# A change to a kernel

A Trainium2 kernel in Tile for eight cores. Each change is traced through the code before it is run; then its result is given, and at the end why.

## The reference

~~~python
import jax, jax.numpy as jnp
from jax import lax
import numpy as np
D_MODEL = 1024
BATCH = 1
SEQ = 2048
DEPTH = 1
CHUNK = 64
D_MIX = D_MODEL
HEAD_DIM = 64
N_HEADS_A = 8
N_HEADS_B = 8
D_A = N_HEADS_A * HEAD_DIM
D_B = N_HEADS_B * HEAD_DIM
SG_BLOCK = 128
Q_BLOCK = 128
D_FF = 2816
CONV_W = 3
EPS = 1e-6
D_IN = 2 * D_A + 3 * D_B + N_HEADS_B
kernel_name = "hymba_gmlp_fox_convffn"
def rms_norm(x, g):
    xf = x.astype(jnp.float32)
    y = xf * lax.rsqrt(jnp.mean(xf * xf, axis=-1, keepdims=True) + EPS)
    return (y * g.astype(jnp.float32)).astype(x.dtype)
def spatial_gating(u, v, ln_g, w_s, b_s):
    B, S, _ = u.shape
    n = S // SG_BLOCK
    v = v.reshape(B, n, SG_BLOCK, N_HEADS_A, HEAD_DIM)
    vf = v.astype(jnp.float32)
    mu = jnp.mean(vf, axis=-1, keepdims=True)
    var = jnp.mean(jnp.square(vf - mu), axis=-1, keepdims=True)
    vn = ((vf - mu) * lax.rsqrt(var + EPS) * ln_g.astype(jnp.float32)).astype(u.dtype)
    pos_chunk = jnp.arange(SG_BLOCK) // CHUNK
    mask = pos_chunk[:, None] >= pos_chunk[None, :]
    w = jnp.where(mask[None], w_s, 0).astype(u.dtype)
    mixed = jnp.einsum('hts,bnshd->bnthd', w, vn) + b_s.T.astype(u.dtype)[None, None, :, :, None]
    out = u.reshape(B, n, SG_BLOCK, N_HEADS_A, HEAD_DIM) * mixed
    return out.reshape(B, S, D_A)
def forgetting_attention(q, k, v, f_logit):
    B, S, H, Dh = q.shape
    n = S // Q_BLOCK
    scale = Dh ** -0.5
    c = jnp.cumsum(jax.nn.log_sigmoid(f_logit.astype(jnp.float32)), axis=1)
    c = c.transpose(0, 2, 1)
    qb = q.reshape(B, n, Q_BLOCK, H, Dh).transpose(1, 0, 3, 2, 4)
    cb = c.reshape(B, H, n, Q_BLOCK).transpose(2, 0, 1, 3)
    kpos = jnp.arange(S)
    def block(args):
        i, qi, ci = args
        s = jnp.einsum('bhtd,bshd->bhts', qi, k, preferred_element_type=jnp.float32) * scale
        s = s + ci[..., :, None] - c[:, :, None, :]
        qpos = i * Q_BLOCK + jnp.arange(Q_BLOCK)
        s = jnp.where(kpos[None, :] <= qpos[:, None], s, -jnp.inf)
        p = jax.nn.softmax(s, axis=-1)
        return jnp.einsum('bhts,bshd->bthd', p.astype(v.dtype), v)
    out = lax.map(block, (jnp.arange(n), qb, cb))
    return out.transpose(1, 0, 2, 3, 4).reshape(B, S, H * Dh)
def conv_ffn(h, w_up, w_conv, b_conv, w_down):
    a = h @ w_up
    C = a.shape[-1]
    a = lax.conv_general_dilated(
        a, w_conv[:, None, :].astype(a.dtype), window_strides=(1,),
        padding=[(CONV_W - 1, 0)], dimension_numbers=('NWC', 'WIO', 'NWC'),
        feature_group_count=C) + b_conv.astype(a.dtype)
    g, val = jnp.split(a, 2, axis=-1)
    return (jax.nn.silu(g) * val) @ w_down
def setup_float32(seed: int = 0) -> dict:
    key = jax.random.key(0)
    ks = jax.random.split(key, 14)
    L = DEPTH
    nrm = jax.random.normal
    return {
        "x": nrm(ks[0], (BATCH, SEQ, D_MODEL), jnp.float32),
        "norm_mix_g": 1.0 + 0.02 * nrm(ks[1], (L, D_MODEL), jnp.float32),
        "w_in": nrm(ks[2], (L, D_MODEL, D_IN), jnp.float32) * D_MODEL ** -0.5,
        "f_bias": 3.0 + 0.5 * nrm(ks[3], (L, N_HEADS_B), jnp.float32),
        "sg_ln_g": 1.0 + 0.02 * nrm(ks[4], (L, N_HEADS_A, HEAD_DIM), jnp.float32),
        "sg_w": nrm(ks[5], (L, N_HEADS_A, SG_BLOCK, SG_BLOCK), jnp.float32) * SG_BLOCK ** -0.5,
        "sg_b": 1.0 + 0.1 * nrm(ks[6], (L, N_HEADS_A, SG_BLOCK), jnp.float32),
        "w_out": nrm(ks[7], (L, D_MIX, D_MODEL), jnp.float32) * D_MIX ** -0.5,
        "norm_ffn_g": 1.0 + 0.02 * nrm(ks[8], (L, D_MODEL), jnp.float32),
        "w_up": nrm(ks[9], (L, D_MODEL, 2 * D_FF), jnp.float32) * D_MODEL ** -0.5,
        "w_conv": nrm(ks[10], (L, CONV_W, 2 * D_FF), jnp.float32) * CONV_W ** -0.5,
        "b_conv": 0.02 * nrm(ks[11], (L, 2 * D_FF), jnp.float32),
        "w_down": nrm(ks[12], (L, D_FF, D_MODEL), jnp.float32) * D_FF ** -0.5,
        "norm_final_g": 1.0 + 0.02 * nrm(ks[13], (D_MODEL,), jnp.float32),
    }
def reference_float32(x, norm_mix_g, w_in, f_bias, sg_ln_g, sg_w, sg_b, w_out,
              norm_ffn_g, w_up, w_conv, b_conv, w_down, norm_final_g):
    B, S, _ = x.shape
    for l in range(DEPTH):
        h = rms_norm(x, norm_mix_g[l])
        z = h @ w_in[l]
        o = 0
        u_a = jax.nn.gelu(z[..., o:o + D_A], approximate=False); o += D_A
        v_a = jax.nn.gelu(z[..., o:o + D_A], approximate=False); o += D_A
        q_b = z[..., o:o + D_B].reshape(B, S, N_HEADS_B, HEAD_DIM); o += D_B
        k_b = z[..., o:o + D_B].reshape(B, S, N_HEADS_B, HEAD_DIM); o += D_B
        v_b = z[..., o:o + D_B].reshape(B, S, N_HEADS_B, HEAD_DIM); o += D_B
        f_logit = z[..., o:o + N_HEADS_B] + f_bias[l].astype(z.dtype)
        out_a = spatial_gating(u_a, v_a, sg_ln_g[l], sg_w[l], sg_b[l])
        out_b = forgetting_attention(q_b, k_b, v_b, f_logit)
        x = x + jnp.concatenate([out_a, out_b], axis=-1) @ w_out[l]
        x = x + conv_ffn(rms_norm(x, norm_ffn_g[l]), w_up[l], w_conv[l], b_conv[l], w_down[l])
    return rms_norm(x, norm_final_g)
_drawn_inputs = setup_float32
def setup_float32(seed=0):
    import zlib
    import numpy as np
    out = dict(_drawn_inputs(seed))
    spreads = {}
    factors = {'norm_mix_g': 3.347,
     'sg_ln_g': 7.966,
     'norm_ffn_g': 12.255,
     'b_conv': 24.799,
     'norm_final_g': 20.645,
     'sg_b': 2.865}
    for name, (base, spread) in spreads.items():
        noise = np.random.default_rng([zlib.crc32(name.encode()), seed]).standard_normal(out[name].shape)
        drawn = base * np.exp(spread * noise) if base else spread * noise
        out[name] = __import__('jax').numpy.asarray(drawn.astype(out[name].dtype))
    for name, factor in factors.items():
        out[name] = (out[name] * factor).astype(out[name].dtype)
    return out
def setup_inputs():
    return {k: jnp.asarray(v).astype(jnp.bfloat16) for k, v in setup_float32(0).items()}
def reference(**inputs):
    out = reference_float32(**{k: v.astype(jnp.float32) for k, v in inputs.items()})
    return jax.tree.map(lambda v: v.astype(jnp.bfloat16), out)
~~~

## The kernel

This version passes the check below. Parts that the changes do not touch are left out, as marked.

~~~python
import numpy as np
import concourse.bass as bass
from concourse import mybir
from concourse.kernels.custom_comms.operand import get_peer_info
from concourse.libnrt import PhysicalAddress, logical_to_physical_core_id
BF = mybir.dt.bfloat16
F32 = mybir.dt.float32
AF = mybir.ActivationFunctionType
ALU = mybir.AluOpType
AX = mybir.AxisListType
NEG = -1.0e30
EPS = 1e-6
# ... lines 13 to 20 left out
def _kernel(tc, ins, outs):
    nc = tc.nc
    out = outs[0]
    V, S, P, T = nc.vector, nc.scalar, nc.gpsimd, nc.tensor
    SYNC = mybir.DependencyInfo(mybir.DependencyClass.Sync, mybir.DependencyReason.DATA)
    def gate(dma, on):
        tc.add_manual_dep(dma.ins, on.ins.name, SYNC, reason="pace the weight loads")
# ... lines 28 to 30 left out
    big = big_cm.__enter__()
    WO, LATE, X2 = 45056, 45056 + 16384, 45056 + 16384 + 24576
    xs = cpool.tile([128, 2, 1024], BF, name="xs")
    ident = cpool.tile([128, 128], BF, name="ident")
# ... lines 35 to 41 left out
    prm_a = cpool.tile([128, 24], F32, name="prm_a")
    prm_b = cpool.tile([128, 88], F32, name="prm_b")
    prm_c = cpool.tile([128, 88], F32, name="prm_c")
# ... lines 45 to 47 left out
    hm = [[cpool.tile([128, 4, 130], BF, name=f"hm{m}{h}") for h in range(2)] for m in range(2)]
    halo_s = cpool.tile([128, 16], BF, name="halo_s")
    halo_r = cpool.tile([128, 9, 16], BF, name="halo_r")
    w_vf = big.tile([128, 8, 520], BF, name="w_vf", offset=0)
    w_qk = [big.tile([128, 8, 512], BF, name=f"w_qk{w}", offset=8320 + 8192 * w) for w in range(2)]
    w_ua = [big.tile([128, 8, 512], BF, name=f"w_ua{w}", offset=8320 + 16384 + 8192 * w) for w in range(2)]
    PT = [big.tile([128, n * 512], BF, name=f"PT{n}", offset=o) for n, o in ((8, 0), (7, 8192), (6, 15360), (5, 21504))]
    w_dn = [big.tile([128, 2, 1024], BF, name=f"w_dn{c}", offset=4096 * c) for c in range(11)]
# ... lines 56 to 58 left out
    nc.scalar.dma_start(out=prm_in_a[0:8, :], in_=r8(ins["norm_mix_g"][0]))
    nc.scalar.dma_start(out=fb[:], in_=ins["f_bias"][0].partition_broadcast(128))
    for m in range(2):
        nc.sync.dma_start(out=xs[:, m, :], in_=ins["x"][0, m * 128:(m + 1) * 128, :])
    w_in = ins["w_in"][0].rearrange("(k p) c -> p k c", p=128)
    nc.sync.dma_start(out=w_vf[:], in_=w_in[:, :, 2048:2568])
    for w in range(2):
        nc.sync.dma_start(out=w_qk[w][:], in_=w_in[:, :, 1024 + 512 * w:1536 + 512 * w])
    for w in (1, 0):
# ... lines 68 to 81 stand in the diff
        def ps_t(name, dt=F32):
            return bank(7, name, dt)
        prm_in_b = sp.tile([88, 128], BF, name="prm_in_b")
        prm_in_c = sp.tile([88, 128], BF, name="prm_in_c")
# ... lines 86 to 89 left out
        lng = big.tile([128, 512], BF, name="lng", offset=LATE + 20544)
        sgw = big.tile([128, 8, 128], BF, name="sgw", offset=LATE + 21568)
        S.preload_act_table_set("natural_log_exp_and_others")
# ... lines 93 to 101 left out
        P.dma_start(out=sel[:], in_=nc.inline_tensor(sel_np, name="sel_tab")[:, :])
        P.affine_select(out=ident[:], in_=ones[:], pattern=[[-1, 128]], compare_op=ALU.is_equal, fill=0.0, base=0,
                        channel_multiplier=1)
        P.affine_select(out=negtri[:], in_=negone[:], pattern=[[1, 128]], compare_op=ALU.is_ge, fill=0.0, base=0,
                        channel_multiplier=-1)
        wps0 = ps_t("warm_ps")
        def warm_up(n):
            for _ in range(n):
                T.matmul(wps0[:, 0:512], lhsT=warm[:, 0:128], rhs=warm[:], start=True, stop=True)
        warm_up(9)
        nc.sync.dma_start(out=lng[:], in_=ins["sg_ln_g"][0].rearrange("h d -> (h d)").partition_broadcast(128))
        nc.sync.dma_start(out=prm_in_b[0:44, :], in_=r8(ins["w_conv"][0, 0]))
        nc.sync.dma_start(out=prm_in_b[44:88, :], in_=r8(ins["w_conv"][0, 1]))
        nc.sync.dma_start(out=prm_in_c[0:44, :], in_=r8(ins["w_conv"][0, 2]))
        nc.sync.dma_start(out=prm_in_c[44:88, :], in_=r8(ins["b_conv"][0]))
        qT = big.tile([128, 2048], BF, name="qT", offset=LATE)
        kT = big.tile([128, 2048], BF, name="kT", offset=LATE + 4096)
        vr = big.tile([128, 16, 65], BF, name="vr", offset=LATE + 8192)
        q_snd = big.tile([64, 8, 256], BF, name="q_snd", offset=LATE + 10272)
        k_snd = big.tile([64, 8, 256], BF, name="k_snd", offset=LATE + 14368)
        c_snd = sp.tile([24, 256], BF, name="c_snd")
        v_snd = big.tile([128, 8, 2, 65], BF, name="v_snd", offset=LATE + 18464)
        pair = lambda x: float(np.array([x * 0x10001], np.uint32).view(np.float32)[0])
        one2, mone2 = pair(0x3F80), pair(0xBF80)
# ... lines 126 to 132 stand in the diff
        V.memset(mhalf[:], -0.5)
        V.memset(halo_r[:, 0, :], 0.0)
        P.affine_select(out=mask_ts[:], in_=zeros[:], pattern=[[-1, 128]], compare_op=ALU.is_ge, fill=NEG, base=0,
                        channel_multiplier=1)
        P.affine_select(out=mask_st[:], in_=zeros[:], pattern=[[1, 128]], compare_op=ALU.is_ge, fill=NEG, base=0,
                        channel_multiplier=-1)
        P.dma_start(out=sgw[:], in_=ins["sg_w"][0].rearrange("h t s -> t h s"))
        P.dma_start(out=prm_in_a[8:16, :], in_=r8(ins["norm_ffn_g"][0]))
        P.dma_start(out=prm_in_a[16:24, :], in_=ins["sg_b"][0])
# ... lines 142 to 146 left out
        tpa = ps_1("tpa", BF)
        T.transpose(tpa[:, 0:8], prm_in_a[0:8, :], ident[0:8, 0:8])
        S.activation(out=junk[:], in_=xs[:, 0, :], func=AF.Square, accum_out=ss[:, 0:1])
        V.tensor_tensor_reduce(out=xn[:, 1, :], in0=xs[:, 1, :], in1=xs[:, 1, :], scale=1.0, scalar=0.0, op0=ALU.mult,
                               op1=ALU.add, accum_out=ss[:, 1:2])
        S.activation(out=rs[:], in_=ss[:], func=AF.Ln, bias=eps[:], scale=1.0 / 1024)
        S.activation(out=rs[:], in_=rs[:], func=AF.Exp, scale=-0.5)
        warm_up(2)
        tps = []
        for m in range(2):
            V.tensor_scalar(out=xn[:, m, :], in0=xs[:, m, :], scalar1=rs[:, m:m + 1], scalar2=None, op0=ALU.mult)
# ... lines 158 to 162 left out
        V.tensor_copy(out=prm_a[:, 0:8], in_=tpa[:, 0:8])
# ... lines 164 to 184 left out
        V.tensor_tensor(out=fa[:], in0=fps[:, 0:16].rearrange("p (m h) -> p m h", m=2),
                        in1=fb[:].unsqueeze(1).to_broadcast([128, 2, 8]), op=ALU.add)
        S.activation(out=fe[:], in_=fa[:], func=AF.Abs)
        S.activation(out=fe[:], in_=fe[:], func=AF.Exp, scale=-1.0)
        S.activation(out=fe[:], in_=fe[:], func=AF.Ln, bias=1.0)
        V.scalar_tensor_tensor(out=ls[:], in0=fa[:], scalar=0.0, in1=fe[:], op0=ALU.min, op1=ALU.subtract)
# ... lines 191 to 213 left out
        for w, snd in ((0, q_snd), (1, k_snd)):
            scl = 0.125 if w == 0 else 1.0
            for cp in range(2):
                ps = ps_1("qkps")
                for c in range(2):
                    for k in range(8):
                        T.matmul(ps[:, c * 256:(c + 1) * 256],
                                 lhsT=w_qk[w][:, k, (2 * cp + c) * 128:(2 * cp + c + 1) * 128],
                                 rhs=hT[:, k, :], start=(k == 0), stop=(k == 7))
                for e in range(2):
                    src = ps[64 * e:64 * e + 64, :].rearrange("p (c t) -> p c t", c=2)
                    dst = snd[:, 4 * e + 2 * cp:4 * e + 2 * cp + 2, :]
                    if cp == 0:
                        S.activation(out=dst, in_=src, func=AF.Copy, scale=scl)
                    else:
                        V.tensor_scalar(out=dst, in0=src, scalar1=scl, scalar2=None, op0=ALU.mult)
                if w == 0 and cp == 0:
                    decay()
        with tc.collective(replica_groups=GROUPS, shared_outs=[qT[0:64, :], kT[0:64, :], kT[67:70, :], vr[:]], sems=3) as cc:
            s_c, s_qk, s_v = cc.sems
            n_c = cc.remote_dma_broadcast_einops(
                kT[67:70, :].rearrange("p (r t) -> p r t", r=8), c_snd[:], remote_sem=s_c, rearrange="R (S a) t -> S a R t")
            nv = cc.remote_dma_broadcast_einops(
                vr[:].rearrange("p (r m) d -> p r (m d)", r=8), v_snd[:].rearrange("p s m d -> p s (m d)"),
                remote_sem=s_v, rearrange="R p S f -> S p R f")
            n = cc.remote_dma_broadcast_einops(
                qT[0:64, :].rearrange("p (r t) -> p r t", r=8), q_snd[:], remote_sem=s_qk, rearrange="R p S f -> S p R f")
            n += cc.remote_dma_broadcast_einops(
                kT[0:64, :].rearrange("p (r t) -> p r t", r=8), k_snd[:], remote_sem=s_qk, rearrange="R p S f -> S p R f")
# ... lines 243 to 250 stand in the diff
        vn = sp.tile([128, 2, 512], BF, name="vn")
        ua_ps = {}
        def ua(half, dst, m, k0=0, k1=8):
            if k0 == 0:
                ua_ps[half, m] = ps_2("uaps")
            ps = ua_ps[half, m]
            for k in range(k0, k1):
                T.matmul(ps[:, 0:512], lhsT=hT[:, k, m * 128:(m + 1) * 128], rhs=w_ua[half][:, k, :],
                         start=(k == 0), stop=(k == 7))
            if k1 == 8:
                S.activation(out=dst[:, m, :], in_=ps[:, 0:512], func=AF.Gelu)
        hv = lambda t: t[:].rearrange("p m (h d) -> p (m h) d", d=64)
        mu = sp.tile([128, 16], F32, name="mu")
        var = sp.tile([128, 16], F32, name="var")
        wT = sp.tile([128, 8, 128], BF, name="wT")
        pre = sp.tile([128, 8], F32, name="pre")
# ... lines 267 to 272 left out
        P.memset(pre[:], 0.0)
        P.memset(selr[64:70, :], 1.0)
        P.memset(selr[64:67, :], 0.0)
        def offsets():
            V.tensor_copy(out=tot[64:70, :], in_=kT[64:70, :].rearrange("p (r t) -> p r t", r=8)[:, :, 255])
            V.tensor_tensor_scan(out=pre[64:70, 1:8], data0=ones[64:70, 0:7], data1=tot[64:70, 0:7], initial=0.0,
                                 op0=ALU.mult, op1=ALU.add)
            ops = ps_1("ops")
            T.matmul(ops[:, 0:8], lhsT=selr[64:70, :], rhs=pre[64:70, :], start=True, stop=True)
            r3 = slice(64, 67)
            V.tensor_copy(out=oh[r3, :], in_=ops[r3, 0:8])
            V.scalar_tensor_tensor(out=o1[r3, :], in0=oh[r3, :], scalar=sel[r3, 0:1], in1=ops[r3, 0:8], op0=ALU.mult, op1=ALU.add)
            V.tensor_copy(out=om[r3, :], in_=o1[r3, :])
            for e in range(2):
                V.scalar_tensor_tensor(out=ol2[r3, :, e], in0=om[r3, :], scalar=sel[r3, 1:2], in1=o1[r3, :],
# ... lines 288 to 302 stand in the diff
        def sg_gain(x):
# ... lines 304 to 329 stand in the diff
        def p1_chunk(g, i, b0, b1):
            if g not in pm_of:
                pm_of[g] = sp.tile([128, 2, 4], F32, name="pm", tag="pm", bufs=3)
            ps = ps_1("p1")
            n = (b1 - b0) * 128
            diag = b1 == i + 1
            T.matmul(ps[:, 0:n], lhsT=qT[:, i * 128:(i + 1) * 128], rhs=kT[:, b0 * 128:b1 * 128], start=True, stop=not diag)
            if diag:
                T.matmul(ps[:, n - 128:n], lhsT=ident[:], rhs=mask_ts[:], start=False, stop=True)
# ... lines 339 to 355 stand in the diff
            ps = p2_of[g, c]
            pt = PT[(7 - g) % 4]
            q0 = g * 256
            n = 512 * h
            for b in range(4 * c + 2 * h, 4 * c + 2 * h + 2):
                diag = b >= 2 * g
                w = 128 if b == 2 * g + 1 else 256
                T.matmul(ps[:, n:n + w], lhsT=kT[:, b * 128:(b + 1) * 128], rhs=qT[:, q0 + 256 - w:q0 + 256],
                         start=True, stop=not diag)
                if diag:
                    T.matmul(ps[:, n:n + 128], lhsT=ident[:], rhs=mask_st[:], start=False, stop=True)
                n += w
            if h == 1 or 4 * c + 2 == 2 * g + 2:
# ... lines 369 to 379 stand in the diff
                o0 = b * 256 + (il * 128 if b < 2 * g + 1 else 0)
                T.matmul(ov[:, il * 65:il * 65 + 65], lhsT=pt[:, o0:o0 + 128], rhs=vr[:, b, :], start=(b == 0), stop=(b == i))
        def pv_rec(g):
            rec_of[g] = sp.tile([128, 2], F32, name="rec", tag="rec", bufs=2)
            V.reciprocal(out=rec_of[g][:], in_=ov_of[g][:, 0:130].rearrange("p (i d) -> p i d", i=2)[:, :, 64])
        def pv_norm(g):
            if g > 3:
                for il in range(2):
                    S.activation(out=o_snd[:, 2 * g + il, :], in_=ov_of[g][:, il * 65:il * 65 + 64], func=AF.Copy,
                                 scale=rec_of[g][:, il:il + 1])
            else:
                V.tensor_tensor(out=o_snd[:, 2 * g:2 * g + 2, :],
                                in0=ov_of[g][:, 0:130].rearrange("p (i d) -> p i d", i=2)[:, :, 0:64],
                                in1=rec_of[g][:].unsqueeze(2).to_broadcast([128, 2, 64]), op=ALU.mult)
        def attention(extra):
            p1 = [(g, i, b0, min(b0 + 4, i + 1)) for g in range(7, -1, -1) for i in (2 * g, 2 * g + 1) for b0 in range(0, i + 1, 4)]
            p2 = [(g, c, h) for g in range(7, -1, -1) for c in range((2 * g + 5) // 4) for h in range(2) if 4 * c + 2 * h < 2 * g + 2]
            pv = [(g, il, b0, min(b0 + 4, 2 * g + il + 1)) for g in range(7, -1, -1) for il in range(2)
                  for b0 in range(0, 2 * g + il + 1, 4)]
            pe = dve = act = pool = 0.0
            a_free, b_free = [0.0, 0.0, 0.0], [0.0, 0.0]
            ready_q, ready_p, normed, ov_at, later = {}, {}, {8: 0.0}, {}, []
            left = lambda lst, g: sum(1 for x in lst if x[0] == g)
# ... lines 403 to 409 stand in the diff
                    cand.append((min(a_free) + hop, 1))
                if p2:
                    g, c, h = p2[0]
                    if h:
                        t = 0.0
                    elif g in ready_q and (g > 3 or not left(pv, g + 4)):
                        t = max(ready_q[g], min(b_free) + hop)
                    else:
                        t = INF
# ... lines 419 to 434 stand in the diff
                    k = min(now)
# ... lines 436 to 450 stand in the diff
                    g, i, b0, b1 = p1.pop(0)
                    n = (b1 - b0) * 128
                    pe += n * 0.52 + (66 if b1 == i + 1 else 0)
                    x = a_free.index(min(a_free))
                    dve = max(dve, pe + hop) + 67 + 1.042 * n
                    a_free[x] = dve
                    p1_chunk(g, i, b0, b1)
# ... lines 458 to 464 stand in the diff
                            mixed.append(x)
# ... lines 466 to 481 stand in the diff
                        dve += tv
                elif k == 3:
                    g, c, h = p2.pop(0)
                    if h == 0:
                        bx = b_free.index(min(b_free))
                        b_free[bx] = INF
                    n = p2_half(g, c, h)
                    pe += (2 * 133) if 4 * c + 2 * h < 2 * g else 4 * 66 + 66
                    if n:
                        act = max(act, pe + hop) + 52 + n / 1.2
                        b_free[bx] = act
                    if not left(p2, g):
# ... lines 494 to 502 stand in the diff
                        def rec(t, g=g):
                            nonlocal dve
                            pv_rec(g)
                            dve = max(dve, t) + 77
                            later.append((dve + hop, lambda t, g=g: norm(t, g)))
                        def norm(t, g):
                            nonlocal act, dve
                            pv_norm(g)
                            if g > 3:
                                act = max(act, t) + 400
# ... lines 513 to 527 stand in the diff
        wps = {}
        def proj(m, nn, k0, k1):
            c = slice(nn * 512, nn * 512 + 512)
# ... lines 531 to 541 stand in the diff
                T.matmul(mx[:, h * 128:(h + 1) * 128], lhsT=wT[:, 4 * hh + h, :],
                         rhs=vn[:, :, 64 * (4 * hh + h):64 * (4 * hh + h) + 64], start=True, stop=True)
            for h4 in range(4):
                h = 4 * hh + h4
                V.scalar_tensor_tensor(
                    out=outa[:, :, 64 * h:64 * h + 64], in0=mx[:, h4 * 128:(h4 + 1) * 128].rearrange("p (m d) -> p m d", m=2),
                    scalar=prm_a[:, 16 + h:17 + h], in1=u[:, :, 64 * h:64 * h + 64], op0=ALU.add, op1=ALU.mult)
        def sg_out():
            tp = ps_1("tpo", BF)
            for m in range(2):
                for k in range(4):
                    T.transpose(tp[:, m * 512 + k * 128:m * 512 + (k + 1) * 128], outa[:, m, k * 128:(k + 1) * 128], ident[:])
            for m in range(2):
                V.tensor_copy(out=mix_s[:, m].rearrange("p k t -> p (k t)"), in_=tp[:, m * 512:m * 512 + 512])
        def ex(f, pe_cost, dve_cost):
            f()
            return pe_cost, dve_cost
        def u_part(x):
            ua(0, u, x // 4, 2 * (x % 4), 2 * (x % 4) + 2)
# ... lines 561 to 575 stand in the diff
        up_g = ins["w_up"][0].rearrange("(k p) (a c) -> p k a c", p=128, a=2)
        dn = ins["w_down"][0].rearrange("(j p) c -> p j c", p=128)
        wo = ins["w_out"][0].rearrange("(k p) c -> p k c", p=128)
        early = [(w_out[:, 2 * h:2 * h + 2, :], wo[:, 2 * h:2 * h + 2, :]) for h in range(2)]
        wb = ins["w_out"][0, 512:1024, :].rearrange("(j s e d) c -> e s d j c", s=2, e=2, d=64)
# ... lines 581 to 585 left out
        def load_early():
            total = sum(cst for cst, _ in reduces)
            acc, marks = 0, []
            for cst, r in reduces:
                marks.append((acc / total, r))
                acc += cst
# ... lines 592 to 598 stand in the diff
        with tc.collective(replica_groups=GROUPS, shared_outs=[o_rcv[:]], sems=1) as cc:
            (s_o,) = cc.sems
            n = cc.remote_dma_broadcast_einops(
                o_rcv[:], o_snd[:].rearrange("p (s m) d -> p s m d", s=8), remote_sem=s_o, rearrange="R p S m d -> S p m R d")
# ... lines 603 to 609 stand in the diff
            if nn == 0:
                P.tensor_scalar(out=ss2[m][0][:], in0=ss2[m][0][:], scalar1=EPS, scalar2=None, op0=ALU.add)
            else:
# ... lines 613 to 619 stand in the diff
                tph[m, h] = bank(((5, 6), (2, 7))[m][h], "tph", BF)
# ... lines 621 to 632 stand in the diff
                T.transpose(tpo[m][:, k * 128:(k + 1) * 128], o_rcv[:, m, 2 * k:2 * k + 2, :].rearrange("p r d -> p (r d)"), ident[:])
        arrive = V.tensor_copy(out=mix_o[1][:].rearrange("p k t -> p (k t)"), in_=tpo[1][:, 0:512])
        S.copy(out=mix_o[0][:].rearrange("p k t -> p (k t)"), in_=tpo[0][:, 0:512])
        for m in (1, 0):
            for nn in range(2):
                proj(m, nn, 4, 8)
# ... lines 639 to 641 left out
        normed(1)
# ... lines 643 to 645 left out
        normed(0)
        for h in range(2):
            P.tensor_copy(out=halo_s[:, 8 * h:8 * h + 8].rearrange("p (k t) -> p k t", k=4), in_=hm[1][h][:, :, 128:130])
        with tc.collective(replica_groups=GROUPS, shared_outs=[halo_r[:]], sems=1) as cc:
            (s_h,) = cc.sems
            n = cc.remote_dma_broadcast_einops(halo_r[:, 1:9, :], halo_s[:], remote_sem=s_h, repeat="R p f -> S p R f")
            cc.wait_inc(s_h, n, acquire=[halo_r[:]])
        dns = [(w_dn[c][:], dn[:, 2 * c:2 * c + 2, :]) for c in range(11)]
        nc.sync.dma_start(out=gfin[:], in_=ins["norm_final_g"][:].partition_broadcast(128))
# ... lines 655 to 658 left out
        for li, (dst, src) in enumerate(late):
            d = nc.sync.dma_start(out=dst, in_=src)
# ... lines 661 to 664 left out
    def to_first(cc, pieces):
        for arm in tc.SwitchCoreId([mybir.EngineType.Pool]):
# ... lines 667 to 669 left out
            if rank:
                info = get_peer_info(arm.pa, core(0))
                for sem, dst, src in pieces:
                    cc.remote_dma(dst[:, rank - 1, :], src, remote_sem=sem, pid=info.peer_pid,
                                  routing_id=info.peer_routing_id, dma_engine_mask=info.peer_dma_mask)
            else:
                total = sum(bin(get_peer_info(core(r), core(0)).peer_dma_mask).count("1") for r in range(1, 8))
                cc.wait_entry_barrier(synchronizes=[dst for _, dst, _ in pieces])
                for sem, dst, _ in pieces:
                    cc.wait_inc(sem, total, acquire=[dst])
    with tc.sbuf_pool(name="ffn", bufs=1, reuse_waits="tile") as fp:
        accs = {}
        ups_n = [0]
        acts = {}
        def up_mm(ps, m, j, a, c0, c1):
# ... lines 685 to 692 stand in the diff
                ups_n[0] += 1
                pss.append(ps)
                for lo in ([0] if between is None else [2]):
                    up_mm(ps, m, j, a, lo, 130)
            if between is not None:
                between()
                for a in range(2):
                    up_mm(pss[a], m, j, a, 0, 2)
            for a in range(2):
                ps = pss[a]
                c = a * NJ + j
                y = fp.tile([128, 128], F32, name=f"y{a}", tag=f"y{a}", bufs=3)
                S.activation(out=y[:], in_=ps[:, 2:130], func=AF.Identity, bias=prm_c[:, 44 + c:45 + c], scale=prm_c[:, c:c + 1])
                V.scalar_tensor_tensor(out=y[:], in0=ps[:, 1:129], scalar=prm_b[:, 44 + c:45 + c], in1=y[:],
                                       op0=ALU.mult, op1=ALU.add)
                z = fp.tile([128, 128], BF if a else F32, name=f"z{a}", tag=f"z{a}", bufs=3)
                V.scalar_tensor_tensor(out=z[:], in0=ps[:, 0:128], scalar=prm_b[:, c:c + 1], in1=y[:], op0=ALU.mult, op1=ALU.add)
                zs.append(z)
            return zs
        def gate_up(m, j, zs):
            sg = fp.tile([128, 128], BF, name="sg", tag="sg", bufs=3)
            S.activation(out=sg[:], in_=zs[0][:], func=AF.Silu)
            at = fp.tile([128, 128], BF, name="at", tag="at", bufs=9)
            P.tensor_tensor(out=at[:], in0=sg[:], in1=zs[1][:], op=ALU.mult)
            acts[m, j] = at
# ... lines 718 to 723 left out
        def finish(m):
# ... lines 725 to 734 left out
            def add(i):
# ... lines 736 to 742 left out
            def scale():
# ... lines 744 to 746 left out
            def mul(i):
# ... lines 748 to 751 left out
                else:
                    V.scalar_tensor_tensor(out=y[:, q(i)], in0=x3[:, q(i)], scalar=sm[:, 0:1], in1=gfin[:, q(i)],
                                           op0=ALU.mult, op1=ALU.mult)
# ... lines 755 to 769 left out
            if last:
                return [f(add, 0), f(square, 0), f(gain, 0, 1), f(bias, 0), f(add, 1), f(square, 1), scale, f(mul, 0, 2, 1, 3), send]
            pcs = [f(add, 0)] + [lambda i=i: (add(i), square(i - 1), gain(i - 1)) for i in range(1, 4)]
            return pcs + [lambda: (square(3), gain(3), bias(0)), scale] + [f(mul, i) for i in range(4)] + [send]
        def halo():
            for h in range(2):
                V.tensor_copy(out=hm[0][h][:, :, 0:2],
                              in_=halo_r[:, :, 8 * h:8 * h + 8].rearrange("p r f -> p r f")[:, bass.ds(pid, 1), :].rearrange("p r (k t) -> p (r k) t", k=4))
# ... lines 778 to 785 stand in the diff
        fcc_cm = tc.collective(replica_groups=GROUPS, shared_outs=[o_last[:], o_first[:]], sems=5)
# ... lines 787 to 801 stand in the diff
                done = True
# ... lines 803 to 808 stand in the diff
        for f in finish(0):
            f()
        fcc_cm.__exit__(None, None, None)
# ... lines 812 to 814 left out
~~~

## The check

Each version is built for the chip and then run in the instruction-level simulator with its race detector on. The run must end, and the outputs must be finite and agree with the reference within bounds. A version can fail by a data race, a semaphore race, a deadlock, NaN or inf, wrong values, a read of memory that it has not written, or a refusal by the build. The simulator fills memory that was never written with NaN and refuses most reads of bytes that still belong to an earlier tile. Tile gives a tile its slot at its first write; tiles of one tag take their slots in the order in which the code first writes them, while other ready work may be reordered; a deadlock over slots is found when the kernel is built.

## Change 1, to the kernel above

~~~diff
--- before.py
+++ after.py
@@ -68,14 +68,14 @@
         nc.sync.dma_start(out=w_ua[w][:], in_=w_in[:, :, 512 * w:512 * w + 512])
     pp_cm = tc.psum_pool(name="ps", bufs=1)
     pp = pp_cm.__enter__()
-    turn = {"n": 0, "A": 0, "B": 0}
+    turn = {"n": 0, "A": 0, "B": 0, "mod": 3}
     def bank(b, name, dt=F32, n=1):
         turn["n"] += 1
         return pp.tile([128, (512 if dt == F32 else 1024) * n], dt, name=f"{name}_{turn['n']}", offset=2048 * b)
     with tc.sbuf_pool(name="st1", bufs=1) as sp:
         def ps_1(name, dt=F32):
             turn["A"] += 1
-            return bank((turn["A"] - 1) % 3, name, dt)
+            return bank((turn["A"] - 1) % turn["mod"], name, dt)
         def ps_2(name, dt=F32):
             turn["B"] += 1
             return bank(3 + 2 * ((turn["B"] - 1) % 2), name, dt, 2)
@@ -126,7 +126,7 @@
         P.memset(kT[64:128, :].bitcast(F32), 0.0)
         P.memset(qT[64:128, :].bitcast(F32), 0.0)
         P.memset(qT[64:70, :].bitcast(F32), one2)
-        P.memset(kT[96:98, :].bitcast(F32), mone2)
+        P.memset(kT[96:97, :].bitcast(F32), mone2)
         P.memset(v_snd[:, :, :, 64:65], 1.0)
         zeros = sp.tile([128, 128], BF, name="zeros")
         V.memset(zeros[:], 0.0)
@@ -243,8 +243,8 @@
             cc.wait_inc(s_c, n_c, acquire=[kT[67:70, :]])
             cc.wait_inc(s_qk, n, acquire=[qT[0:64, :], kT[0:64, :]])
             cc.wait_inc(s_v, nv, acquire=[vr[:]])
-        nm3 = sp.tile([128, 16, 32], BF, name="nm3")
-        P.memset(nm3[:], 0.0)
+        nmz = sp.tile([128, 16, 98], BF, name="nmz")
+        P.memset(nmz[:].rearrange("p i c -> p (i c)").bitcast(F32), 0.0)
         u = sp.tile([128, 2, 512], BF, name="u")
         va = big.tile([128, 2, 512], F32, name="va", offset=X2)
         cen = big.tile([128, 2, 512], F32, name="cen", offset=X2 + 4096)
@@ -288,15 +288,19 @@
                                        op0=ALU.mult, op1=ALU.add)
             V.tensor_copy(out=kT[r3, :].bitcast(F32).rearrange("p (r t) -> p r t", r=8),
                           in_=ol2[r3].rearrange("p r e -> p (r e)").bitcast(F32).unsqueeze(2).to_broadcast([3, 8, 128]))
-        def sg_mu(m):
-            V.tensor_reduce(out=mu[:, 8 * m:8 * m + 8], in_=hv(va)[:, 8 * m:8 * m + 8, :], axis=AX.X, op=ALU.add)
+        part = big.tile([128, 16, 32], F32, name="part", offset=33792)
+        def head_sums(dst):
+            src, w = hv(va), 32
+            while w > 1:
+                P.tensor_tensor(out=part[:, :, 0:w], in0=src[:, :, 0:w], in1=src[:, :, w:2 * w], op=ALU.add)
+                src, w = part, w // 2
+            P.tensor_tensor(out=dst[:], in0=part[:, :, 0], in1=part[:, :, 1], op=ALU.add)
         ua(1, va, 0)
         offsets()
         ua(1, va, 1)
-        sg_mu(0)
         def sg_cen():
-            sg_mu(1)
-            V.tensor_scalar(out=mu[:], in0=mu[:], scalar1=1.0 / 64, scalar2=None, op0=ALU.mult)
+            head_sums(mu)
+            P.tensor_scalar(out=mu[:], in0=mu[:], scalar1=1.0 / 64, scalar2=None, op0=ALU.mult)
             P.tensor_tensor(out=hv(cen), in0=hv(va), in1=mu[:].unsqueeze(2).to_broadcast([128, 16, 64]), op=ALU.subtract)
         def sg_sq():
             S.activation(out=va[:], in_=cen[:], func=AF.Square)
@@ -304,26 +308,25 @@
             m, c = x // 2, slice(256 * (x % 2), 256 * (x % 2) + 256)
             P.tensor_tensor(out=cen[:, m, c], in0=cen[:, m, c], in1=lng[:, c], op=ALU.mult)
         def sg_var():
-            V.tensor_reduce(out=var[:], in_=hv(va), axis=AX.X, op=ALU.add)
+            head_sums(var)
         def sg_vn():
             S.activation(out=var[:], in_=var[:], func=AF.Ln, bias=eps[:], scale=1.0 / 64)
             S.activation(out=var[:], in_=var[:], func=AF.Exp, scale=-0.5)
-        def sg_vn2():
-            V.tensor_tensor(out=hv(vn), in0=hv(cen), in1=var[:].unsqueeze(2).to_broadcast([128, 16, 64]), op=ALU.mult)
+            P.tensor_tensor(out=hv(vn), in0=hv(cen), in1=var[:].unsqueeze(2).to_broadcast([128, 16, 64]), op=ALU.mult)
         def sg_wT():
             tpw = ps_1("tpw", BF)
             for h in range(8):
                 T.transpose(tpw[:, h * 128:(h + 1) * 128], sgw[:, h, :], ident[:])
-            V.tensor_copy(out=wT[:].rearrange("p h t -> p (h t)"), in_=tpw[:])
+            S.copy(out=wT[:].rearrange("p h t -> p (h t)"), in_=tpw[:])
             P.memset(wT[64:128, :, 0:64], 0.0)
         def conv_prm():
             tpb = ps_1("tpb", BF)
             T.transpose(tpb[:, 0:88], prm_in_b[:], ident[0:88, 0:88])
             T.transpose(tpb[:, 128:216], prm_in_c[:], ident[0:88, 0:88])
             T.transpose(tpb[:, 256:280], prm_in_a[:], ident[0:24, 0:24])
-            V.tensor_copy(out=prm_a[:, 8:24], in_=tpb[:, 264:280])
-            V.tensor_copy(out=prm_b[:], in_=tpb[:, 0:88])
-            V.tensor_copy(out=prm_c[:], in_=tpb[:, 128:216])
+            S.copy(out=prm_a[:, 8:24], in_=tpb[:, 264:280])
+            S.copy(out=prm_b[:], in_=tpb[:, 0:88])
+            S.copy(out=prm_c[:], in_=tpb[:, 128:216])
         o_snd = sp.tile([128, 16, 64], BF, name="o_snd")
         reduces = []
         pm_of, ov_of, rec_of, p2_of = {}, {}, {}, {}
@@ -339,17 +342,12 @@
             r = V.tensor_reduce(out=pm_of[g][:, i % 2, b0 // 4:b0 // 4 + 1], in_=ps[:, 0:n], axis=AX.X, op=ALU.max)
             reduces.append((n, r))
         def p1_max(g):
-            nc_ = g // 2 + 1
-            nm = sp.tile([128, 2], F32, name="nm", tag="nm", bufs=2)
-            V.tensor_reduce(out=nm[:], in_=pm_of[g][:, :, 0:nc_], axis=AX.X, op=ALU.max)
-            P.tensor_copy(out=nm3[:, 2 * g:2 * g + 2, 0], in_=nm[:])
-            P.tensor_tensor(out=nm3[:, 2 * g:2 * g + 2, 1], in0=nm[:], in1=nm3[:, 2 * g:2 * g + 2, 0], op=ALU.subtract)
+            V.tensor_reduce(out=nmz[:, 2 * g:2 * g + 2, 96], in_=pm_of[g][:, :, 0:g // 2 + 1], axis=AX.X, op=ALU.max)
         def rowmax(g):
-            tr = sp.tile([128, 2, 32], BF, name="tr", tag="tr", bufs=2)
-            V.transpose(out=tr[:], in_=nm3[:, 2 * g:2 * g + 2, :])
-            rows = qT[96:98, g * 256:(g + 1) * 256].rearrange("p (i q r) -> p i q r", i=2, q=4)
-            for q in range(4):
-                P.tensor_copy(out=rows[:, :, q, :], in_=tr[32 * q:32 * q + 2, :, :])
+            tr = ps_1("tr")
+            for il in range(2):
+                T.matmul(tr[0:97, il * 128:il * 128 + 128], lhsT=nmz[:, 2 * g + il, 0:97], rhs=ident[:], start=True, stop=True)
+            S.copy(out=qT[96:97, g * 256:(g + 1) * 256], in_=tr[96:97, 0:256])
         def p2_half(g, c, h):
             if h == 0:
                 p2_of[g, c] = ps_2("p2")
@@ -369,11 +367,13 @@
                 S.activation(out=pt[:, c * 1024:c * 1024 + n], in_=ps[:, 0:n], func=AF.Exp)
                 return n
             return 0
-        in_t = lambda g: g > 3 or g == 1
+        in_t = lambda g: g > 3 or g in (0, 2)
         def pv_part(g, il, b0, b1):
             pt = PT[(7 - g) % 4]
             if g not in ov_of:
-                ov_of[g] = ps_t("ov") if in_t(g) else ps_1("ov") if g else bank(2, "ov")
+                ov_of[g] = bank(7 if in_t(g) else 2, "ov")
+                if g == 3:
+                    turn["mod"] = 2
             ov = ov_of[g]
             i = 2 * g + il
             for b in range(b0, b1):
@@ -403,7 +403,7 @@
             hop = 110
             INF = 1e12
             mixed = []
-            done_pre = False
+            fill = extra["fill"]
             while p1 or p2 or pv:
                 cand = []
                 if p1:
@@ -419,16 +419,14 @@
                     cand.append((t, 3))
                 if pv:
                     g = pv[0][0]
-                    if g not in ready_p or (not in_t(g) and g not in ov_at and p1):
+                    if g not in ready_p or (g <= 3 and p1):
                         t = INF
-                    elif g == 1:
-                        t = max(ready_p[g], normed[4])
-                    elif g == 0:
-                        t = max(ready_p[g], a_free[2] + hop if g not in ov_at else 0.0)
-                    elif g <= 3:
-                        t = max(ready_p[g], min(a_free) + hop if g not in ov_at else 0.0)
+                    elif g > 3:
+                        t = max(ready_p[g], normed[g + 1]) if g + 1 in normed else INF
                     else:
-                        t = max(ready_p[g], normed[g + 1]) if g in ready_p and g + 1 in normed else INF
+                        t = max([ready_p[g]] + [normed[x] for x in (g + 2,) if x in normed and x < 8]) if g == 3 or g + 2 in normed else INF
+                        if g == 3 and g not in ov_at:
+                            t = max(t, a_free[2] + hop)
                     cand.append((t, 2))
                 now = [k for t, k in cand if t <= pe]
                 if now:
@@ -436,15 +434,15 @@
                 else:
                     t, k = min(cand + [(x[0], 9) for x in later])
                     assert t < INF
-                    pe = max(pe, t)
+                    pe0, pe = pe, max(pe, t)
                 for it in sorted([x for x in later if x[0] <= pe], key=lambda x: x[0]):
                     later.remove(it)
                     it[1](it[0])
-                if not done_pre and not p1 and not p2 and len(mixed) == 3 and (2 in ov_at or not left(pv, 2)):
-                    done_pre = True
-                    extra["pre"]()
-                    pe += 2640
-                    continue
+                if not now and len(mixed) == 3 and fill and turn["mod"] == 2:
+                    while fill and pe0 + 263 <= t + 100:
+                        fill.pop(0)()
+                        pe0 += 263
+                    pe = max(pe, pe0)
                 if k == 9:
                     continue
                 if k == 1:
@@ -458,7 +456,7 @@
                     lf = left(p1, g)
                     if not lf:
                         p1_max(g)
-                        dve += 210
+                        dve += 80
                         def mix(t, x):
                             nonlocal pe, dve
                             extra["mix", x]()
@@ -466,16 +464,17 @@
                             pe = max(pe, t) + (270 if x < 2 else 540)
                             dve = max(dve, pe + hop) + (1100 if x < 2 else 700)
                         def move(t, g=g):
-                            nonlocal dve
+                            nonlocal pe, act
                             rowmax(g)
-                            dve = max(dve, t) + 140
-                            ready_q[g] = dve + 950
+                            pe = max(pe, t) + 132
+                            x = a_free.index(min(a_free))
+                            act = max(act, pe + hop) + 264
+                            a_free[x] = act
+                            ready_q[g] = act + hop
                             if g == 0:
-                                dve += 1200
-                                extra["vn"]()
                                 for x in range(3):
-                                    later.append((dve + 300 + 1200 * x, lambda t, x=x: mix(t, x)))
-                        later.append((dve + 550, move))
+                                    later.append((dve + 100 + 1200 * x, lambda t, x=x: mix(t, x)))
+                        later.append((dve + hop, move))
                     if (g, lf) in extra:
                         tp, tv = extra[g, lf]()
                         pe += tp
@@ -494,9 +493,9 @@
                         ready_p[g] = act + hop
                 else:
                     g, il, b0, b1 = pv.pop(0)
-                    if not in_t(g) and g not in ov_at:
-                        ov_at[g] = a_free.index(min(a_free)) if g else 2
-                        a_free[ov_at[g]] = INF
+                    if g == 3:
+                        ov_at[g] = 2
+                        a_free[2] = INF
                     pv_part(g, il, b0, b1)
                     pe += (b1 - b0) * 34
                     if not left(pv, g):
@@ -513,15 +512,14 @@
                                 normed[g] = act + hop
                             else:
                                 dve = max(dve, t) + 210
-                                if g != 1:
-                                    a_free[ov_at[g]] = dve
+                                normed[g] = dve + hop
                         later.append((pe + hop, rec))
             while later:
                 it = min(later, key=lambda x: x[0])
                 later.remove(it)
                 it[1](it[0])
-            if not done_pre:
-                extra["pre"]()
+            for f in fill:
+                f()
         outa = sp.tile([128, 2, 512], BF, name="outa")
         mix_s = sp.tile([128, 2, 4, 128], BF, name="mix_s")
         mix_o = [sp.tile([128, 4, 128], BF, name=f"mix_o{m}") for m in range(2)]
@@ -531,11 +529,14 @@
             for k in range(k0, k1):
                 T.matmul(wps[m, nn][:], lhsT=mix_s[:, m, k, :] if k < 4 else mix_o[m][:, k - 4, :], rhs=w_out[:, k, c],
                          start=False, stop=(k == 7))
-        def pre(m):
-            for nn in range(2):
+        def pre(m, nn, k):
+            if k < 0:
+                if (m, nn) == (1, 0):
+                    load_early()
                 wps[m, nn] = bank((3, 0)[m] + nn, "wps")
                 T.matmul(wps[m, nn][:], lhsT=ident[:], rhs=xs[:, m, nn * 512:nn * 512 + 512], start=True, stop=False)
-                proj(m, nn, 0, 4)
+            else:
+                proj(m, nn, k, k + 1)
         def sg_mix(hh):
             mx = ps_1("mx")
             for h in range(4):
@@ -561,15 +562,14 @@
             if x == 7:
                 S.preload_act_table_set("natural_log_exp_and_others")
         extra = {(7, 7 - x): lambda x=x: ex(lambda: u_part(x), 530, 0) for x in range(8)}
-        extra[7, 6] = lambda: (sg_cen(), ex(lambda: u_part(1), 530, 700))[1]
-        extra[7, 1] = lambda: (sg_sq(), ex(lambda: u_part(6), 530, 0))[1]
-        for x, at in enumerate(((6, 6), (6, 2), (5, 4), (5, 0))):
+        sg_cen()
+        extra[6, 5] = lambda: ex(sg_sq, 0, 0)
+        for x, at in enumerate(((6, 6), (6, 4), (6, 3), (6, 2))):
             extra[at] = lambda x=x: ex(lambda: sg_gain(x), 0, 0)
-        extra[5, 2] = lambda: ex(sg_wT, 530, 600)
-        extra[4, 2] = lambda: ex(conv_prm, 150, 400)
-        extra[3, 2] = lambda: ex(sg_var, 0, 1200)
-        extra[2, 1] = lambda: ex(sg_vn, 0, 0)
-        extra["vn"] = sg_vn2
+        extra[5, 4] = lambda: ex(sg_wT, 530, 0)
+        extra[4, 2] = lambda: ex(conv_prm, 150, 0)
+        extra[6, 1] = lambda: ex(sg_var, 0, 0)
+        extra[4, 5] = lambda: ex(sg_vn, 0, 0)
         extra["mix", 0] = lambda: sg_mix(0)
         extra["mix", 1] = lambda: sg_mix(1)
         extra["mix", 2] = lambda: sg_out()
@@ -592,7 +592,7 @@
             for li, (dst, src) in enumerate(early):
                 d = nc.sync.dma_start(out=dst, in_=src)
                 gate(d, [r for f, r in marks if f <= 0.85 * li / len(early)][-1])
-        extra["pre"] = lambda: (load_early(), pre(1))
+        extra["fill"] = [lambda nn=nn, k=k: pre(1, nn, k) for nn in range(2) for k in range(-1, 4)]
         attention(extra)
         S.preload_act_table_set("silu_and_others")
         o_rcv = sp.tile([128, 2, 8, 64], BF, name="o_rcv")
@@ -603,7 +603,9 @@
             cc.wait_inc(s_o, n, acquire=[o_rcv[:]])
         ss2 = [[sp.tile([128, 1], F32, name=f"ss2{m}{h}") for h in range(2)] for m in range(2)]
         rs2 = [sp.tile([128, 1], F32, name=f"rs2{m}") for m in range(2)]
-        xm = [[sp.tile([128, 512], BF, name=f"xm{m}{h}") for h in range(2)] for m in range(2)]
+        gffn = sp.tile([128, 512], BF, name="gffn")
+        P.dma_start(out=gffn[:], in_=ins["norm_ffn_g"][0, 0:512].partition_broadcast(128))
+        xm = [[big.tile([128, 512], BF, name=f"xm{m}{h}", offset=40960 + 1024 * (2 * m + h)) for h in range(2)] for m in range(2)]
         tph = {}
         def square(m, nn):
             S.activation(out=junk[:, 0:512], in_=wps[m, nn][:], func=AF.Square, scale=1.0 / 32, accum_out=ss2[m][nn][:])
@@ -613,7 +615,7 @@
                 P.tensor_tensor(out=ss2[m][0][:], in0=ss2[m][0][:], in1=ss2[m][1][:], op=ALU.add)
                 P.tensor_tensor(out=rs2[m][:], in0=ss2[m][0][:], in1=mhalf[:, 0:1], op=ALU.pow)
         def normed(m):
-            V.tensor_scalar(out=xm[m][0][:], in0=wps[m, 0][:], scalar1=rs2[m][:, 0:1], scalar2=None, op0=ALU.mult)
+            V.scalar_tensor_tensor(out=xm[m][0][:], in0=wps[m, 0][:], scalar=rs2[m][:, 0:1], in1=gffn[:], op0=ALU.mult, op1=ALU.mult)
             S.activation(out=xm[m][1][:], in_=wps[m, 1][:], func=AF.Copy, scale=rs2[m][:, 0:1])
         def flip(m):
             for h in range(2):
@@ -621,12 +623,12 @@
                 for k in range(4):
                     T.transpose(tph[m, h][:, k * 128:(k + 1) * 128], xm[m][h][:, k * 128:(k + 1) * 128], ident[:])
         def gained(m):
-            V.tensor_tensor(out=hm[m][0][:, :, 2:130], in0=tph[m, 0][:, 0:512].rearrange("p (k t) -> p k t", k=4),
-                            in1=prm_a[:, 8:12].unsqueeze(2).to_broadcast([128, 4, 128]), op=ALU.mult)
-            for k in range(4):
-                S.activation(out=hm[m][1][:, k, 2:130], in_=tph[m, 1][:, k * 128:(k + 1) * 128], func=AF.Copy,
-                             scale=prm_a[:, 12 + k:13 + k])
-        pre(0)
+            S.copy(out=hm[m][0][:, :, 2:130], in_=tph[m, 0][:, 0:512].rearrange("p (k t) -> p k t", k=4))
+            V.tensor_tensor(out=hm[m][1][:, :, 2:130], in0=tph[m, 1][:, 0:512].rearrange("p (k t) -> p k t", k=4),
+                            in1=prm_a[:, 12:16].unsqueeze(2).to_broadcast([128, 4, 128]), op=ALU.mult)
+        for nn in range(2):
+            for k in range(-1, 4):
+                pre(0, nn, k)
         tpo = [bank((6, 5)[m], "tpo2", BF) for m in range(2)]
         for m in (1, 0):
             for k in range(4):
@@ -685,8 +687,10 @@
             for k in range(8):
                 T.matmul(ps[:, c0:c1], lhsT=w_up[j // 2][:, k, a, (j % 2) * 128:(j % 2) * 128 + 128],
                          rhs=hm[m][k // 4][:, k % 4, c0:c1], start=(k == 0), stop=(k == 7))
-        def up(m, j, between=None):
+        def up(m, j, between=None, prev=None):
             zs = []
+            if prev is not None:
+                gate_up(*prev)
             pss = []
             for a in range(2):
                 ps = bank((2, 7, 5, 6)[ups_n[0] % 4], "up")
@@ -778,8 +782,8 @@
         def first_half():
             flip(0)
             gained(0)
-            V.tensor_copy(out=hm[1][0][:, :, 0:2], in_=hm[0][0][:, :, 128:130])
-            S.copy(out=hm[1][1][:, :, 0:2], in_=hm[0][1][:, :, 128:130])
+            S.copy(out=hm[1][0][:, :, 0:2], in_=hm[0][0][:, :, 128:130])
+            V.tensor_copy(out=hm[1][1][:, :, 0:2], in_=hm[0][1][:, :, 128:130])
         def keep(m, nn):
             S.copy(out=x2[:, m, nn * 512:nn * 512 + 512], in_=wps[m, nn][:])
         o_first = fp.tile([128, 7, 1024], BF, name="o_first")
@@ -787,15 +791,15 @@
         fcc = fcc_cm.__enter__()
         steps = [(m, j) for m in (1, 0) for j in range(NJ)]
         pend, done = [], False
-        nd = 0
+        nd, prev = 0, None
         for x, (m, j) in enumerate(steps):
             if x == NJ - 6:
                 halo()
-            zs = up(m, j, None if x else first_half)
-            while nd <= x - 2 - x // 10:
+            zs = up(m, j, None if x else first_half, prev)
+            while nd <= x - 3 - x // 11:
                 down(*steps[nd])
                 nd += 1
-            gate_up(m, j, zs)
+            prev = (m, j, zs)
             if x < 4:
                 keep((1, 1, 0, 0)[x], x % 2)
             if nd >= NJ and not done:
@@ -803,6 +807,7 @@
                 pend = finish(1)
             if pend:
                 pend.pop(0)()
+        gate_up(*prev)
         while nd < len(steps):
             down(*steps[nd])
             nd += 1
~~~

### Trace

1. Hunks in diff order.
- `turn` gains `"mod": 3`, so `ps_1` rotates PSUM banks 0..mod-1.
- The `mone2` memset covers `kT[96:97]`, not two rows.
- `nm3` gives way to `nmz` [128,16,98] bf16.
- `part` [128,16,32] F32 sits at big offset 33792. `head_sums` on gpsimd replaces the vector reductions for `mu` and `var`.
- `sg_vn` absorbs `sg_vn2`. Several PSUM copies move from vector to scalar.
- `p1_max` writes `nmz[..., 96]`, and `rowmax` becomes an identity matmul plus a scalar copy.
- `ov` banks become 7 or 2, with `mod` set to 2 at g=3.
- The planner in `attention` changes, and `pre` becomes the list `fill`.
- The `extra` schedule moves `sg_cen`, `sg_sq`, `sg_var`, `sg_vn`, the last three gains and `sg_wT`.
- `gffn` is new, and `xm` moves to big offset 40960.
- `gained` is split between scalar and vector differently, and `gate_up` is delayed by one step.

2. Row maximum. `nmz` holds 16*98 = 1568 bf16, an even count, so the F32 bitcast memset covers it. Column 96 of block 2g+il receives the maximum. The matmul with `lhsT=nmz[:, 2*g+il, 0:97]` gives `tr[0:97]`, whose row 96 is that column laid out along 128 tokens. `S.copy` moves row 96 to `qT[96:97]`, starting at partition 96 on both sides. The chunk counts fit: g=7 has 4 chunks per i and `g // 2 + 1` = 4; g=1 and g=0 have one each. Could a single bf16 piece of the maximum be too coarse? The same rounded shift enters every score of a row, including the sum taken through the ones column of `vr`, so it cancels in `rec`. Row 97 is now zero in both `kT` and `qT`. The GpSimd engine does not touch PSUM here.

3. `part` covers bytes 33792 to 35840. `w_ua[1]` covers 32896 to 41088, and its last reads are `ua(1, va, 1)`, issued before `sg_cen()`. The largest `PT` end is 21504+5120 = 26624, and `w_ua[0]` ends at 32896. There is no other printed overlap while `part` is live. The halving runs w = 32, 16, 8, 4, 2, then adds columns 0 and 1: 64 terms, the right sum. Each in-place add has output equal to `in0` and disjoint from `in1`.

4. Order of the gated statistics. `extra` is keyed by `(g, lf)` with `lf = left(p1, g)` taken after `p1.pop(0)`. For g=6, i=12 and i=13 give 4 chunks each, 8 in all, so `lf` runs 7, 6, 5, 4, 3, 2, 1, 0. The new entries are `extra[6, 5]` = `sg_sq`, and gains x=0..3 at (6,6), (6,4), (6,3), (6,2). Does every gain follow the square? The value 6 is met before 5, so `sg_gain(0)` is issued before `sg_sq()`.

5. What that does. `sg_gain(0)` has m=0 and c=0:256, and runs `P.tensor_tensor(out=cen[:, m, c], in0=cen[:, m, c], in1=lng[:, c], op=ALU.mult)`. `sg_sq` then runs `S.activation(out=va[:], in_=cen[:], func=AF.Square)` over all of `cen`. Tile tracks the read after write in code order, so the square sees the multiplied values in `cen[:, 0, 0:256]`; there is no race. The other three gains come after the square and are ordered by write after read. Previously `sg_sq` stood at (7,1), ahead of every gain.

6. Does anything undo it? `sg_var` sums `va`, and `sg_vn` forms (var/64+eps)^-0.5 and multiplies the gained `cen` by it. For heads 0 to 3 of row tile m=0 the result is cen*g / rms(cen*g), where the reference has cen*g / rms(cen). `sg_ln_g` is about 7.966 with small spread, so those `vn` are about 8 times too small. They feed `sg_mix(0)`, where `mixed` should have a part of several units beside a bias near 2.9. A quarter of `out_a`, on every core, is then finite but plainly wrong, and goes through `w_out` to the output.

7. PSUM turns. `ov` for g=3 takes bank 2 only when `p1` is empty, through `g <= 3 and p1`. Afterwards `ps_1` alternates banks 0 and 1. `fill` writes `wps[1, nn]` to banks 0 and 1, and requires `len(mixed) == 3`. Mixes are queued by `move` at g=0, the last `rowmax`, so no `ps_1` tile is first written after `fill` inside the loop. If the loop ends early, `later` is drained before `for f in fill`. Bank 7 serves 7..4, 2, 0 and bank 2 serves 3, 1; the planner uses `normed[g + 2]` for 2, 1 and 0. In the final INF assertion, `a_free[2] = INF` is set only after `p1` is done, so the p1 candidate stays finite.

8. `load_early()` is issued at `pre(1, 0, -1)`, before the first `proj` that reads `w_out`, and `reduces` is complete by then.

9. `xm` fills 40960 to 45056, exactly `w_dn[10]`. `flip(0)` in `first_half` reads `xm[0]` after the late loads are issued in code. Could the load overwrite it? Tile's release depends on all accessors, so the `w_dn[10]` load waits for `flip(0)`. Whether that wait holds up something `flip(0)` needs depends on the order of `late`, whose lines are left out; no cycle is visible. `down` first reads `w_dn[10]` at j=20.

10. `gffn` holds the first 512 gains, matching columns of `xm[m][0]`; `hm[m][0]` is then a plain copy, and `hm[m][1]` uses `prm_a[:, 12:16]`. Each gain is applied once.

11. `gate_up(*prev)` runs at the start of the next `up`, and downs lag by at least 3, so `acts` exists at each `down`. Late in the loop `nd` trails x by about 6, so fewer than 9 `at` tiles are live. The z tags have 3 slots and need about 2. The last `gate_up(*prev)` precedes the final downs.

12. Weighing. The reordered gain is certain on every schedule, since it is fixed by code order and tracked dependencies. The `xm` overlay is the only other risk, and the printed lines do not turn it into a fault. The forecast is a run that ends with finite outputs outside the bounds, because the variance for four heads of the first row tile is taken from already scaled values.

Verdict before the run: it gives wrong values (chance of passing: 4 in 100).

### Result

The version gave wrong values.

~~~text
AssertionError: relative error 5.398396e-01 > 2e-2
assert 0.5398395530250621 < 0.02
~~~

## Trying a fix

Steps 4 and 5 hold this fault: `sg_gain(0)` at `(6, 6)` precedes `sg_sq` at `(6, 5)`. The message's relative error 5.398396e-01 against 2e-2 is the finite error forecast there. A repair must square `cen` before any gain; exchanging these two places keeps the new schedule.

~~~diff
--- before.py
+++ after.py
@@ -564,6 +564,6 @@
         extra = {(7, 7 - x): lambda x=x: ex(lambda: u_part(x), 530, 0) for x in range(8)}
         sg_cen()
-        extra[6, 5] = lambda: ex(sg_sq, 0, 0)
-        for x, at in enumerate(((6, 6), (6, 4), (6, 3), (6, 2))):
+        extra[6, 6] = lambda: ex(sg_sq, 0, 0)
+        for x, at in enumerate(((6, 5), (6, 4), (6, 3), (6, 2))):
             extra[at] = lambda x=x: ex(lambda: sg_gain(x), 0, 0)
         extra[5, 4] = lambda: ex(sg_wT, 530, 0)
~~~

For g=6 the count `lf` falls from 7 to 0, so `sg_sq` is issued at 6, the gains at 5, 4, 3 and 2, `sg_var` at 1, and `sg_vn` later at (4, 5). The square then reads only centred values, and every gain waits for it. No key is used twice and no tile is added. The remaining risk is a smaller value error hidden behind the large one, perhaps in the single bf16 maximum or the `xm` overlay; the trace makes both unlikely. Chance of passing: 93 in 100.

The patched version passed the check.

The pass confirms that this order alone caused the error over the bound; the patched version was not run on a chip. The patch cures the fault and adds no more order than the square needs. It gives up one slot: the square is issued one chunk of `p1` earlier and `sg_gain(0)` one later. Moving only the gains to later keys would also serve, for example `(6, 4)`, `(6, 3)`, `(6, 2)` and `(6, 0)`, though no run tested that.

## Why change 1 failed

The deciding rule is how Tile orders accesses: a later read in code order takes the last value written, and Tile keeps that order. It guards against a race, not against a program written in the wrong order. Before the change the keys protected these lines, since every chunk of g=7 is popped before the first of g=6. The fault does not rest on the simulator, since the ordered program itself is wrong.

The trace in hindsight. The trace's forecast was right. Steps 4 to 6 decided it, and the count of 8 chunks for g=6 holds.

Step 9 rested on the left-out order of `late`. The patched version keeps that `xm` placement, `mod`, `fill` and the delayed `gate_up`, so the check accepts them together; no run tested one of them alone, and that settles nothing about a chip.

To carry over. When work with an in-place update is rescheduled through countdown keys, list the keys in the order they are met and check that every reader of the old value still comes before the update.
